# A change to a kernel

A Trainium2 kernel in raw Bass. Each change is traced through the code before it is run; then its result is given, and at the end why.

## The inputs

From the reference program:

~~~python
D_MODEL = 1024
BATCH = 1
SEQ = 128
DEPTH = 1
DEC_BATCH = 1
DEC_SEQ = 512
PAST_LEN = 256
GRID_W = 64
D_ATTN = D_MODEL // 2
HEAD_DIM = 64
N_HEADS_A = D_ATTN // HEAD_DIM
WIN_ROWS = 8
WIN_COLS = 16
D_POOL = D_MODEL // 4
POOL_WINDOWS = (2, 4, 8, 16)
POOL_GROUP_DIM = D_POOL // len(POOL_WINDOWS)
D_CONV = D_MODEL // 4
CONV_WIDTH = 31
D_MIX = D_ATTN + D_POOL + D_CONV
D_IN = 3 * D_ATTN + D_POOL + 2 * D_CONV
N_EXPERTS = 16
N_GROUPS = 4
EXPERTS_PER_GROUP = N_EXPERTS // N_GROUPS
TOP_K = 2
D_FF = 512
EPS = 1e-6
kernel_name = "hybrid_natten_pool_conformer_moe_diffusion_step"
_drawn_inputs = setup_inputs
def setup_inputs(seed: int = 0) -> dict:
    key = jax.random.key(seed)
    ks = jax.random.split(key, 32)
    def nrm(k, shape, s):
        return jax.random.normal(k, shape, jnp.float32) * s
    return {
        "x_prompt": nrm(ks[0], (BATCH, SEQ, D_MODEL), 1.0),
        "x_sample": nrm(ks[1], (DEC_BATCH, DEC_SEQ, D_MODEL), 1.0),
        "cache_k": nrm(ks[2], (DEC_BATCH, DEPTH, PAST_LEN, N_HEADS_A, HEAD_DIM), 1.0),
        "cache_v": nrm(ks[3], (DEC_BATCH, DEPTH, PAST_LEN, N_HEADS_A, HEAD_DIM), 1.0),
        "c": nrm(ks[4], (DEC_BATCH, D_MODEL), 1.0),
        "c_ctx": nrm(ks[5], (D_MODEL,), 1.0),
        "w_ada": nrm(ks[6], (DEPTH, D_MODEL, 6 * D_MODEL), 0.5 * D_MODEL ** -0.5),
        "b_ada": nrm(ks[7], (DEPTH, 6 * D_MODEL), 0.02),
        "norm1_g": 1.0 + nrm(ks[8], (DEPTH, D_MODEL), 0.1),
        "norm2_g": 1.0 + nrm(ks[9], (DEPTH, D_MODEL), 0.1),
        "w_in": nrm(ks[10], (DEPTH, D_MODEL, D_IN), D_MODEL ** -0.5),
        "w_out": nrm(ks[11], (DEPTH, D_MIX, D_MODEL), D_MIX ** -0.5),
        "rpb": nrm(ks[12], (DEPTH, N_HEADS_A, 2 * WIN_ROWS - 1, 2 * WIN_COLS - 1), 0.1),
        "pool_w": nrm(ks[13], (DEPTH, len(POOL_WINDOWS), POOL_GROUP_DIM, POOL_GROUP_DIM), POOL_GROUP_DIM ** -0.5),
        "pool_scale": 1.0 + nrm(ks[14], (DEPTH, D_POOL), 0.1),
        "conv_w": nrm(ks[15], (DEPTH, CONV_WIDTH, D_CONV), CONV_WIDTH ** -0.5),
        "conv_b": nrm(ks[16], (DEPTH, D_CONV), 0.02),
        "conv_ln_g": 1.0 + nrm(ks[17], (DEPTH, D_CONV), 0.1),
        "conv_ln_b": nrm(ks[18], (DEPTH, D_CONV), 0.02),
        "conv_pw_w": nrm(ks[19], (DEPTH, D_CONV, D_CONV), D_CONV ** -0.5),
        "conv_pw_b": nrm(ks[20], (DEPTH, D_CONV), 0.02),
        "w_router": nrm(ks[21], (D_MODEL, N_EXPERTS), D_MODEL ** -0.5),
        "b_router": nrm(ks[22], (N_EXPERTS,), 0.01),
        "moe_w_gate": nrm(ks[23], (DEPTH, N_EXPERTS, D_MODEL, D_FF), D_MODEL ** -0.5),
        "moe_w_up": nrm(ks[24], (DEPTH, N_EXPERTS, D_MODEL, D_FF), D_MODEL ** -0.5),
        "moe_w_down": nrm(ks[25], (DEPTH, N_EXPERTS, D_FF, D_MODEL), D_FF ** -0.5),
        "final_g": 1.0 + nrm(ks[26], (D_MODEL,), 0.1),
    }
def setup_inputs(seed=0):
    import zlib
    import numpy as np
    out = dict(_drawn_inputs(seed))
    spreads = {}
    factors = {'cache_k': 3.01,
     'rpb': 8.0,
     'pool_scale': 2.688,
     'conv_b': 6.061,
     'conv_ln_g': 2.879,
     'conv_ln_b': 6.258,
     'conv_pw_b': 8.0}
    for name, (base, spread) in spreads.items():
        noise = np.random.default_rng([zlib.crc32(name.encode()), seed]).standard_normal(out[name].shape)
        drawn = base * np.exp(spread * noise) if base else spread * noise
        out[name] = __import__('jax').numpy.asarray(drawn.astype(out[name].dtype))
    for name, factor in factors.items():
        out[name] = (out[name] * factor).astype(out[name].dtype)
    return out
~~~

## The kernel

This version passes the check below. Parts that the changes do not touch are left out, as marked.

~~~python
from contextlib import ExitStack
import numpy as np
import concourse.bass as bass
from concourse import mybir
from concourse.alu_op_type import AluOpType as ALU
ACT = mybir.ActivationFunctionType
F32 = mybir.dt.float32
U32 = mybir.dt.uint32
I32 = mybir.dt.int32
AX = mybir.AxisListType
P = 128
D = 1024
# ... lines 13 to 16 left out
TT = NTOK // P
ROWS, COLS = 8, 64
G, GC = 8, 8
H, DH = 8, 64
DA = H * DH
# ... lines 22 to 49 left out
CW = [("ident", P), ("tri", P), ("ones", P), ("iota", P), ("tok", TT), ("tie", 16),
      ("edge", 32), ("invw", 2), ("cols2", 2), ("mask", 3 * 256), ("thr", 8)]
# ... lines 52 to 66 left out
    _o += _w
NCW = _o
def shape_constants():
    c = np.zeros((P, CWID), np.float32)
    def put(name, v):
        c[:, CO[name][0]:CO[name][1]] = v
    p = np.arange(P)
    put("ident", np.eye(P))
    put("tri", p[:, None] < p[None, :])
    put("ones", 1.0)
    put("iota", p[None, :])
    put("tok", p[:, None] + P * np.arange(TT)[None, :])
    put("tie", (np.arange(4)[None, :] < np.arange(4)[:, None]).reshape(1, 16))
    e = np.ones((P, 2, 2, 8))
    w_of = np.array([[2, 4], [8, 16]])
    for ch in range(2):
        for half in range(2):
            w = w_of[ch, half]
            for i in range(8):
                e[64 * half:64 * half + 64, ch, 0, i] = w / min(w, i + w // 2)
                e[64 * half:64 * half + 64, ch, 1, i] = w / min(w, 8 - i + w // 2)
    put("edge", e.reshape(P, 32))
# ... lines 89 to 97 stand in the diff
        kcol = (2 * t - 1 + gk) * 8 + kc
        cs = np.clip(qcol - WC // 2, 0, COLS - WC)
        ok = (kcol[None] >= cs[:, None]) & (kcol[None] < cs[:, None] + WC) & (kcol[None] >= 0) & (kcol[None] < COLS)
        m[:, v] = np.where(ok, 0.0, NEG)
    put("mask", m.reshape(P, 768))
    return c
def fill_plan():
    plan = [(("vec",), "D")]
    plan += [(("xT", i, h), "AD"[h]) for i in range(TT) for h in range(2)]
    for j in (0, 2):
        plan += [(("ada", j), "A"), (("adT", j), "A")]
    plan += [(("cw",), "D")]
    for j in (1, 3):
        plan += [(("ada", j), "A"), (("adT", j), "A")]
    plan += [(("pa", m), "A") for m in range(4)] + [(("pac",), "A"), (("ada", 4), "A")]
    plan += [(("g", m), "A") for m in range(2)] + [(("gc",), "A"), (("adT", 4), "A"), (("ada", 5), "A")]
    plan += [(("q", m), "A") for m in range(4)] + [(("qc",), "A"), (("adT", 5), "A"), (("ada", 6), "A")]
    plan += [(("ck", i), "A") for i in range(2)]
    plan += [(("k", m), "A") for m in range(4)] + [(("kc",), "A"), (("adT", 6), "A"), (("ada", 7), "A")]
    plan += [(("mu",), "D"), (("muc",), "D")]
    plan += [(("v", m), "A") for m in range(2)] + [(("var",), "D"), (("varc",), "D")]
    plan += [(("v", m), "A") for m in range(2, 4)] + [(("vc",), "A"), (("adT", 7), "A"), (("ada", 8), "A")]
# ... lines 120 to 142 left out
PAIRS = 4 * H
# ... lines 144 to 152 left out
LAST = {3: ("pac",), 4: ("gc",), 0: ("qc",), 1: ("kc",), 2: ("vc",)}
# ... lines 154 to 163 left out
def build(nc, t):
# ... lines 165 to 187 left out
    ss = sb("ss", [P, 3, TT])
# ... lines 189 to 193 left out
    def K(name):
        return cst[:, CO[name][0]:CO[name][1]]
    def V(name):
        return (vecT if name in dict(VR) else cwT)[:, VO[name][0]:VO[name][0] + VO[name][1]]
    ident = K("ident")
    hT = ra[:, :].rearrange("p (k n) -> p k n", k=KD)
    bc = ra[:, 0:4096].rearrange("p (b n) -> p b n", b=4)
    cuts, o = [], 0
    for n in (4 * NTOK, 4 * 640, 4 * PAST, 4 * NCTX, 4 * 520, 520, 2 * 520, 512, H * 256, 1024, 2048, 1024):
        cuts.append(rb[:, o:o + n])
        o += n
    assert o <= 16984
    qT, kT, kcT, kpT = (v.rearrange("p (m n) -> p m n", m=4) for v in cuts[0:4])
    vl = cuts[4].rearrange("p (j h e) -> p j h e", j=4, h=H)
    vp = cuts[5].rearrange("p (h e) -> p h e", h=H)
    vc = cuts[6].rearrange("p (j h e) -> p j h e", j=2, h=H)
    at = cuts[7]
    raw = cuts[8].rearrange("p (h r w) -> p h r w", h=H, r=8)
    bm = cuts[9].rearrange("p (b n) -> p b n", b=4)
    pr = cuts[10].rearrange("p (b n) -> p b n", b=4)
    pts = cuts[11].rearrange("p (b n) -> p b n", b=2)
    hT0 = cuts[9].rearrange("p (k n) -> p k n", k=KD)
    ckr = cuts[10][:, 0:1024].rearrange("p (j n) -> p j n", j=2)
# ... lines 217 to 221 left out
    before = rb[:, 13568 + 10 * NT:13568 + 10 * NT + (TT + 1) * NE]
# ... lines 223 to 228 left out
    yc = re[:, 0:e0].rearrange("p (m n) -> p m n", m=2)
    sg = re[:, e0:e1].rearrange("p (m n) -> p m n", m=2)
    acc = re[:, e1:e2].rearrange("p (m n) -> p m n", m=2)
    df = re[:, e2:e3].rearrange("p (m n) -> p m n", m=2)
    rs = re[:, 0:NTOK]
    mrow = re[0:64, 5312:5440]
    vrow, cwrow, rprow = re[:, 5000:5128], re[:, 5128:5256], re[:, 5256:5304]
    h2T = re[:, 0:5120].rearrange("p (k n) -> p k n", k=KD)
    xg = rc[:, 0:2048].rearrange("p (b n) -> p b n", b=2)
    xt = rc[:, 2048:4096].rearrange("p (b k n) -> p b k n", b=2, k=KD)
    hid = rc[:, 4096:5120].rearrange("p (b n) -> p b n", b=2)
    yo = re[:, 0:2048].rearrange("p (b n) -> p b n", b=2)
    gs = re[:, 2048:3072].rearrange("p (b n) -> p b n", b=2)
    hidT = re[:, 3072:4096].rearrange("p (b n) -> p b n", b=2)
    wset = [[slots[:, s, :] for s in EVEN], [odd[:, q, :] for q in range(3)]]
    fy = slots[:, :, :].rearrange("p a b -> p (a b)")[:, 0:2 * TT * D].rearrange("p (c k n) -> p c k n", c=TT, k=2)
    pa_, pb_ = ra[:, 4096:4416], ra[:, 4416:4736]
    rw = re[:, 5120:5440]
    S = {n: sem(n) for n in """cst_in vec_in cw_in small_in poolw_in cachek_in cachev_in rpb_in rpad_out rwin_out raw_in bc_in bc2_in
        psum_full evac_a evac_d cond_zero cond_ready ssq_ready ms_ready sqrt_ready xn_ready mod_ready h_ready h0_ready
        pads_ready rpad_ready ones_ready tap_done df_ready sq_ready sd_ready yn_ready
# ... lines 250 to 256 stand in the diff
    x_in = [sem(f"x_in{i}") for i in range(TT)]
    h2_out = [sem(f"h2_out{i}") for i in range(2)]
    xg_in = [sem(f"xg_in{i}") for i in range(2)]
    y_out = [sem(f"y_out{i}") for i in range(2)]
    fy_in = [sem(f"fy_in{i}") for i in range(TT)]
    def chained(eng, name):
        n = [0]
        def link(ins):
            n[0] += 1
            ins.then_inc(S[name], 1)
            eng.wait_ge(S[name], n[0])
        return link
    def filled(eng, *key):
        eng.wait_ge(S["psum_full"], NTH[key] + 1)
        return bank[BANK[key]]
# ... lines 272 to 280 stand in the diff
    def over_tiles(eng, body, over_body=None):
        for n in range(NE):
            body(n // 2, n % 2)
        eng.wait_ge(S["oi_ready"], 1)
        more = eng.value_load(oi[0:1, 0:1], min_val=0, max_val=MAXOV)
        for b in range(2):
            with eng.If(more > b):
                (over_body or body)(NE // 2, b)
        with eng.If(more > 2):
            with eng.Fori(NE // 2 + 1, NE // 2 + MAXOV // 2) as i:
                for b in range(2):
                    with eng.If(more > i * 2 + (b - NE)):
                        (over_body or body)(i, b)
                eng.nop()
    def turn(i, b):
        return 2 * i + b if isinstance(i, int) else NE
    def place(n):
        return VISIT[n] if n < NE else n
    def cap(n):
        return CAP[VISIT[n]] if n < NE else P
    def pieces(n):
        return {P: 1, 96: 6, 64: 2}[cap(n)]
    def stored(b, n):
        return 16 * sum(pieces(m) for m in range(b, min(n, NE), 2))
    def y_stored(i, b):
        if isinstance(i, int):
            return stored(b, 2 * i + b) + 16 * max(0, i - NE // 2)
        return i * 16 + (stored(b, NE) - 16 * (NE // 2))
    block = ctx.enter_context(nc.Block())
    @block.sync
    def _(sp):
        sp.dma_start(cst[:, :], t["consts"]).then_inc(S["cst_in"], 16)
# ... lines 313 to 321 stand in the diff
                sp.dma_start(pww[:, :, :], t["conv_pw_w"][0].rearrange("(k p) n -> p k n", p=P)).then_inc(S["small_in"], 16)
                sp.dma_start(wr[:, :, :], t["w_router"].rearrange("(k p) n -> p k n", p=P)).then_inc(S["small_in"], 16)
                sp.dma_start(br[:, :], t["b_router"].rearrange("(a n) -> a n", a=1).to_broadcast([P, NE])).then_inc(S["small_in"], 16)
            if n == 7:
                sp.dma_start(ckr[:, :, :], t["cache_k"][0, 0].rearrange("(j p) h e -> p j (h e)", p=P)).then_inc(S["cachek_in"], 16)
                for j in range(2):
                    sp.dma_start(vc[:, j, :, 0:DH], t["cache_v"][0, 0, j * P:(j + 1) * P]).then_inc(S["cachev_in"], 16)
            if BEFORE[n] is not None:
                sp.wait_ge(S["psum_full"], NTH[LOADS[BEFORE[n]][1]] + 1)
            kind, j = key
            if kind == "ada":
                src = t["w_ada"][0].rearrange("(k p) n -> p k n", p=P)[:, :, 512 * j:512 * j + 512]
            elif kind == "in":
                src = t["w_in"][0].rearrange("(k p) n -> p k n", p=P)[:, :, 512 * j:min(512 * j + 512, 2304)]
            else:
                src = t["w_out"][0].rearrange("(k p) n -> p k n", p=P)[:, 4 * j:4 * j + 4, :]
            if n == 9:
                sp.wait_ge(S["zeros_ready"], 1)
                for q in range(NE, BIG):
                    sp.dma_start(t["yd"][q * P:(q + 1) * P, :], cuts[11]).then_inc(S["zeros_out"], 16)
                for q in range(NE):
                    if CAP[q] < P:
                        sp.dma_start(t["yd"][q * P + CAP[q]:(q + 1) * P, :], cuts[11][0:P - CAP[q], :]).then_inc(S["zeros_out"], 16)
# ... lines 345 to 395 left out
            sp.wait_ge(S["gu_full"], tile * 2 + 2)
            load(b, 1, e)
            sp.wait_ge(S["y_full"], tile * 2 + 2)
            load(b, 2, e)
        for b in range(2):
            with sp.If(more > b):
                load_more(b, NE - 2 + b, b)
            store(b, NE - 2 + b)
        def over_pair(i):
            for b in range(2):
                with sp.If(more > i * 2 + (2 + b)):
                    load_more(b, i * 2 + (NE + b), i * 2 + (2 + b))
                with sp.If(more > i * 2 + b):
                    store(b, i * 2 + (NE + b))
                    sp.wait_ge(y_out[b], i * 16 + (stored(b, NE) + 16))
                    sp.sem_inc(S["over_stored"], 1)
        over_pair(0)
        with sp.If(more > 2):
            with sp.Fori(1, MAXOV // 2) as i:
                over_pair(i)
                sp.nop()
        for b in range(2):
# ... lines 418 to 434 stand in the diff
        sc = nc.scalar
        def evac(out, in_, func=ACT.Copy, last=True, **kw):
            ins = sc.activation(out, in_, func, **kw)
            if last:
                ins.then_inc(S["evac_a"], 1)
        o = 0
        for name, rows in VR:
            src = t[name]
            if len(src.shape) == 2:
                src = src[0]
            act.dma_start(vrow[o:o + rows, :], src.rearrange("(a p) -> a p", p=P)).then_inc(S["vec_in"], 16)
            o += rows
        emptied(act, "vec")
        act.wait_ge(S["cond_zero"], 1)
        sc.activation(cond[:, :, 0], V("c_ctx"), ACT.Silu)
        sc.activation(cond[:, :, 1], V("c"), ACT.Silu).then_inc(S["cond_ready"], 1)
        def ada(j):
            if j:
                filled(act, "adT", {2: 0, 1: 2, 3: 1}.get(j, j - 1))
            b = filled(act, "ada", j)
            evac(adr[:, :], b[:, 0:P])
        def adT(j):
            b = filled(act, "adT", j)
# ... lines 458 to 464 stand in the diff
        ins.then_inc(S["ssq_ready"], 1)
        act.wait_ge(S["ms_ready"], 1)
        sc.activation(ss[:, 1, :], ss[:, 0, :], ACT.Sqrt).then_inc(S["sqrt_ready"], 1)
        for i in range(TT):
            b = filled(act, "xT", i, 0)
            evac(hT[:, 0:4, i * P:(i + 1) * P], b[:, :].rearrange("p (k n) -> p k n", k=4))
        for j in (0, 2, 1, 3):
            ada(j)
            adT(j)
        act.wait_ge(S["pads_ready"], 2)
        for m in range(4):
            b = filled(act, "pa", m)
            dst = up[:, m, PADP:PADP + NLAT] if m < 2 else yc[:, m - 2, HALO:HALO + NLAT]
            evac(group(dst), ungroup(b[:, :]))
        b = filled(act, "pac")
        four = b[:, :].rearrange("p (m n) -> p m n", m=4)
        evac(up[:, :, CTXP + PADP:CTXP + PADP + NCTX], four[:, 0:2], last=False)
        evac(yc[:, :, CTXC + HALO:CTXC + HALO + NCTX], four[:, 2:4])
        ada(4)
        for m in range(2):
            b = filled(act, "g", m)
# ... lines 486 to 490 left out
        for m in range(4):
            b = filled(act, "q", m)
            evac(qT[:, m, 0:NLAT], b[:, :], scale=DH ** -0.5)
        b = filled(act, "qc")
        evac(qT[:, :, NLAT:NTOK], b[:, :].rearrange("p (m n) -> p m n", m=4), scale=DH ** -0.5)
# ... lines 496 to 506 left out
        b = filled(act, "kc")
# ... lines 508 to 511 left out
        def swish():
            act.wait_ge(S["yn_ready"], 1)
            for m in range(2):
                for dst, src in ((sg[:, m, 0:NLAT], acc[:, m, 0:NLAT]),
                                 (sg[:, m, NLAT:NTOK], acc[:, m, CTXC:CTXC + NCTX])):
                    ins = sc.activation(dst, src, ACT.Silu, scale=V("conv_ln_g")[:, m:m + 1], bias=V("conv_ln_b")[:, m:m + 1])
            ins.then_inc(S["act_ready"], 1)
        emptied(act, "muc")
        sc.activation(sg[:, :, 0:NLAT], acc[:, :, 0:NLAT], ACT.Square)
        sc.activation(sg[:, :, NLAT:NTOK], acc[:, :, CTXC:CTXC + NCTX], ACT.Square).then_inc(S["sq_ready"], 1)
        for j in range(4):
            b = filled(act, "v", j)
            evac(vl[:, j, :, 0:DH], b[:, :].rearrange("p (h e) -> p h e", h=H))
            if j == 2:
                emptied(act, "varc")
                sc.activation(rs, rs, ACT.Sqrt).then_inc(S["sd_ready"], 1)
        swish()
        b = filled(act, "vc")
        evac(vp[:, :, 0:DH], b[:, :].rearrange("p (h e) -> p h e", h=H))
# ... lines 531 to 534 left out
        for m in range(2):
            b = filled(act, "pl", m)
            evac(ungroup(mT[:, 4 + m, 0:NLAT]), group(b[:, :]), ACT.Identity, scale=V("pool_scale")[:, m:m + 1])
        b = filled(act, "plc")
        for m in range(2):
            evac(mT[:, 4 + m, NLAT:NTOK], b[:, m * P:(m + 1) * P], ACT.Identity, last=m == 1,
                 scale=V("pool_scale")[:, m:m + 1])
# ... lines 542 to 558 left out
        for i in range(STEPS):
            for u in (i, i + 1) if i < PAIRS and i % 2 == 0 else ():
# ... lines 561 to 563 left out
                sc.activation(pr[:, u % 4, 0:256], pr[:, u % 4, 0:256], ACT.Exp, bias=nmx)
# ... lines 565 to 573 left out
            if i > PAIRS and BESIDE.get(i - 1, "-")[0] == "Sc":
                j = BESIDE[i - 1][1]
                emptied(act, "Sc", j)
                sc.activation(pr[:, j, :], pr[:, j, :], ACT.Exp).then_inc(S["expc_done"], 1)
# ... lines 578 to 583 left out
        def rms2(i):
# ... lines 585 to 587 left out
            sc.activation(junk2, x[:, i, :], ACT.Square, accum_out=ss[:, 0, i:i + 1]).then_inc(S["ssq2_ready"], 1)
            act.wait_ge(S["ms2_ready"], i + 1)
            sc.activation(ss[:, 1, i:i + 1], ss[:, 0, i:i + 1], ACT.Sqrt).then_inc(S["sqrt2_ready"], 1)
# ... lines 591 to 596 left out
        for i in range(1, TT + LAG):
# ... lines 598 to 601 left out
            if i >= LAG:
                c = i - LAG
                if c == TT - LAG:
                    emptied(act, "lg", c - 1)
                    sc.activation(rw[:, 0:c * NE], rw[:, 0:c * NE], ACT.Sigmoid).then_inc(S["aff_ready"], 1)
                b = filled(act, "lg", c)
                evac(rw[:, c * NE:(c + 1) * NE], b[:, 0:NE], ACT.Copy if c < TT - LAG else ACT.Sigmoid)
        def xt_out(i, b):
# ... lines 610 to 612 left out
            sc.activation(xt[:, b, 0:4, 0:c], bank[0][:, :].rearrange("p (k n) -> p k n", k=4)[:, :, 0:c],
                          ACT.Copy).then_inc(S["xt_evac_a"], 1)
        def tiles(i, b):
# ... lines 616 to 618 left out
            w = 512 if c == P else 4 * c
            sc.activation(gs[:, b, 0:w], bank[2][:, 0:w], ACT.Silu).then_inc(S["silu_done"], 1)
            xt_out(i + b, 1 - b)
            act.wait_ge(S["hidT_full"], i * 4 + (2 * b + 1))
            ge(act, "y_full", i * 4 + (2 * b - 2))
            w = 128 if c == 64 else 256
            sc.activation(hidT[:, b, 0:w], bank[6][:, 0:w], ACT.Copy).then_inc(S["hidT_evac_a"], 1)
            act.wait_ge(S["y_full"], i * 4 + (2 * b + 1))
            ge(act, y_out[b], y_stored(i, b))
            w = 256 if c == 64 else 512
            sc.activation(yo[:, b, 0:w], bank[4][:, 0:w], ACT.Copy).then_inc(S["y_evac_a"], 1)
        xt_out(0, 0)
        over_tiles(act, tiles)
        def gate(c):
            act.wait_ge(fy_in[c], 32)
            sc.activation(fy[:, c, 0, :], fy[:, c, 0, :], ACT.Copy, scale=wts[:, 0, c:c + 1]).then_inc(S["first_ready"], 1)
        gate(0)
        gate(1)
        for d in range(TT):
            act.wait_ge(S["x2_ready"], d + 1)
            sc.activation(fy[:, d, 1, :], x[:, d, :], ACT.Square, accum_out=ss[:, 0, d:d + 1]).then_inc(S["ssq3_ready"], 1)
            if d + 2 < TT:
# ... lines 641 to 649 stand in the diff
        v = nc.vector
        def evac(out, in_):
            v.tensor_copy(out, in_).then_inc(S["evac_d"], 1)
        b = filled(dve, "vec")
        evac(vecT[:, :], b[:, 0:NVEC])
        dve.wait_ge(S["ssq_ready"], 1)
        v.tensor_scalar(ss[:, 0, :], ss[:, 0, :], 1.0 / D, EPS, ALU.mult, ALU.add).then_inc(S["ms_ready"], 1)
        dve.wait_ge(S["sqrt_ready"], 1)
        link(v.reciprocal(ss[:, 2, :], ss[:, 1, :]))
        for i in range(TT):
            if i >= 2:
                filled(dve, "xT", i - 2, 1)
            v.tensor_scalar(xn[:, i % 2, :], x[:, i, :], ss[:, 2, i:i + 1], None, ALU.mult).then_inc(S["xn_ready"], 1)
            if i >= 1:
                b = filled(dve, "xT", i - 1, 1)
                evac(hT[:, 4:8, (i - 1) * P:i * P], b[:, :].rearrange("p (k n) -> p k n", k=4))
        b = filled(dve, "xT", TT - 1, 1)
        evac(hT[:, 4:8, (TT - 1) * P:TT * P], b[:, :].rearrange("p (k n) -> p k n", k=4))
        b = filled(dve, "cw")
        evac(cwT[:, :], b[:, 0:NCW])
        emptied(dve, "xT", TT - 1, 0)
        emptied(dve, "xT", TT - 1, 1)
# ... lines 672 to 697 left out
        for key, a, w in (("var", 0, NLAT), ("varc", NLAT, NCTX)):
# ... lines 699 to 706 left out
        def norm(u):
# ... lines 708 to 718 left out
            v.tensor_tensor(dst, ob[:, :, 0:DH],
                            rw[:, 4 * u:4 * u + 4].unsqueeze(2).to_broadcast([P, 4, DH]), ALU.mult).then_inc(S["o_free"], 1)
        def prompt_scores(j):
# ... lines 722 to 725 left out
            v.tensor_tensor(pr[:, j, :].rearrange("p (h n) -> p h n", h=4), four,
                            st[:, 0, 4 * j:4 * j + 4].unsqueeze(2).to_broadcast([P, 4, P]),
                            ALU.subtract).then_inc(S["evac_d"], 1)
        def add_mixed(i, hf):
# ... lines 730 to 733 left out
            link(v.tensor_tensor(b[:, :], b[:, :], bc[:, 0 if i < 4 else 1, cols], ALU.mult))
            v.tensor_tensor(x[:, i, cols], x[:, i, cols], b[:, :], ALU.add).then_inc(S["evac_d"], 1)
        beside = {"Sc": prompt_scores, "wo": add_mixed}
        for i in range(STEPS):
            if i < PAIRS:
# ... lines 739 to 743 left out
                link(v.tensor_tensor_reduce(pr[:, i % 4, 0:256], b[:, 0:256], bm[:, i % 4, :], 1.0, st[:, 0, i:i + 1],
# ... lines 745 to 750 left out
        for i in range(TT):
# ... lines 752 to 758 left out
            v.tensor_scalar(ss[:, 0, i:i + 1], ss[:, 0, i:i + 1], 1.0 / D, EPS, ALU.mult, ALU.add).then_inc(S["ms2_ready"], 1)
            dve.wait_ge(S["sqrt2_ready"], i + 1)
            link(v.reciprocal(ss[:, 2, i:i + 1], ss[:, 1, i:i + 1]))
# ... lines 762 to 768 left out
            ins = v.scalar_tensor_tensor(h2[:, i % 2, :], x[:, i, :], ss[:, 2, i:i + 1],
                                         bc[:, 2, :] if i < 4 else bc2[:, 0, :], ALU.mult, ALU.mult)
# ... lines 771 to 785 left out
        def beats(values, groups, out):
            w = 16 * groups
            mine = values.rearrange("p (g e) -> p g e", g=groups).unsqueeze(3).to_broadcast([P, groups, 4, 4])
            other = values.rearrange("p (g e) -> p g e", g=groups).unsqueeze(2).to_broadcast([P, groups, 4, 4])
# ... lines 790 to 792 left out
            tie = K("tie").unsqueeze(1).to_broadcast([P, groups, 16])
# ... lines 794 to 800 left out
        link(v.tensor_tensor(sel[:, 0:early].rearrange("p (i e) -> p i e", i=TT - 1),
                             aff[:, 0:early].rearrange("p (i e) -> p i e", i=TT - 1),
                             br[:, :].unsqueeze(1).to_broadcast([P, TT - 1, NE]), ALU.add))
# ... lines 804 to 811 left out
        in_g = ing.unsqueeze(2).to_broadcast([P, TT * NG, EPG])
# ... lines 813 to 825 left out
        def pick(dst, vals):
            w = two.rearrange("p (k i e) -> p k i e", k=2, i=TT)
            link(v.tensor_tensor(w, hot.rearrange("p k (i e) -> p k i e", i=TT),
                                 vals.unsqueeze(1).to_broadcast([P, 2, TT, NE]), ALU.mult))
# ... lines 830 to 834 left out
        link(v.tensor_tensor(no_later, K("iota")[:, 0:NE].unsqueeze(1).to_broadcast([P, NE, NE]),
                             K("iota")[:, 0:NE].unsqueeze(2).to_broadcast([P, NE, NE]), ALU.is_le))
# ... lines 837 to 848 left out
        link(v.tensor_copy(base[:, 0:2], K("iota")[:, 0:2]))
        link(v.scalar_tensor_tensor(key, rows, float(NE), K("iota")[:, 0:NE], ALU.mult, ALU.subtract))
        link(v.tensor_tensor(pairs, key[:, 2:NE].unsqueeze(1).to_broadcast([P, 14, 14]),
                             key[:, 2:NE].unsqueeze(2).to_broadcast([P, 14, 14]), ALU.is_gt))
# ... lines 853 to 861 left out
        link(v.tensor_tensor(over5, excess.unsqueeze(2).to_broadcast([P, NE, 5]),
                             K("thr")[:, 0:5].unsqueeze(1).to_broadcast([P, NE, 5]), ALU.is_gt))
        link(v.tensor_reduce(nov, over5, AX.X, ALU.add))
        sums = room[:, 336:592].rearrange("p (e f) -> p e f", f=NE)
        link(v.tensor_tensor(sums, nov.unsqueeze(1).to_broadcast([P, NE, NE]),
# ... lines 867 to 871 left out
        link(v.tensor_tensor(hits, hot.rearrange("p k (i e) -> p (k i) e", e=NE).unsqueeze(1).to_broadcast([P, 3, 2 * TT, NE]),
                             tab.unsqueeze(2).to_broadcast([P, 3, 2 * TT, NE]), ALU.mult))
# ... lines 874 to 878 left out
        link(v.tensor_tensor(over4, ov.rearrange("p k i -> p (k i)").unsqueeze(2).to_broadcast([P, 2 * TT, 4]),
                             K("thr")[:, 1:5].unsqueeze(1).to_broadcast([P, 2 * TT, 4]), ALU.is_ge))
# ... lines 881 to 892 left out
        link(v.tensor_tensor(th, K("iota")[:, 0:NT].unsqueeze(1).unsqueeze(1).to_broadcast([P, 2, TT, NT]),
                             til.unsqueeze(3).to_broadcast([P, 2, TT, NT]), ALU.is_equal))
        v.tensor_tensor(th, th, K("tok").unsqueeze(1).unsqueeze(3).to_broadcast([P, 2, TT, NT]),
                        ALU.mult).then_inc(S["tiles_hot"], 1)
        for k in range(2):
            v.tensor_tensor(rowhot[:, k * TT:(k + 1) * TT, :], K("iota").unsqueeze(1).to_broadcast([P, TT, P]),
                            row[:, k].unsqueeze(2).to_broadcast([P, TT, P]), ALU.is_equal).then_inc(S["rows_hot"], 1)
# ... lines 900 to 904 left out
        jj = K("iota")[:, 0:MAXOV].unsqueeze(2).to_broadcast([P, MAXOV, NE])
        def row16(ap):
            return ap.unsqueeze(1).to_broadcast([P, MAXOV, NE])
# ... lines 908 to 911 left out
        link(v.tensor_tensor(tv, tv, row16(K("iota")[:, 0:NE]), ALU.mult))
        link(v.tensor_reduce(names[:, 1:1 + MAXOV], tv, AX.X, ALU.add))
        link(v.tensor_tensor(pairs, K("iota")[:, 2:NE].unsqueeze(2).to_broadcast([P, 14, 14]),
                             base[:, 2:NE].unsqueeze(1).to_broadcast([P, 14, 14]), ALU.is_equal))
        link(v.tensor_tensor(pairs, pairs, K("iota")[:, 2:NE].unsqueeze(1).to_broadcast([P, 14, 14]), ALU.mult))
# ... lines 917 to 933 left out
            c = cap(turn(i, b))
            dve.wait_ge(S["silu_done"], i * 2 + (b + 1))
            dve.wait_ge(S["gu_full"], i * 4 + (2 * b + 2))
            ge(dve, "hidT_full", i * 4 + (2 * b - 2))
            for cols in {P: (slice(0, 256), slice(256, 512)), 96: (slice(0, 256), slice(256, 384)),
                         64: (slice(0, 128), slice(128, 256))}[c]:
                v.tensor_tensor(hid[:, b, cols], gs[:, b, cols], bank[3][:, cols], ALU.mult).then_inc(S["hid_done"], 1)
            dve.wait_ge(S["hidT_full"], i * 4 + (2 * b + 2))
            ge(dve, "y_full", i * 4 + (2 * b - 2))
            a, w = {P: (256, 256), 96: (256, 128), 64: (128, 128)}[c]
            v.tensor_copy(hidT[:, b, a:a + w], bank[7][:, 0:w]).then_inc(S["hidT_evac_d"], 1)
            xt_out(i + b, 1 - b)
            dve.wait_ge(S["y_full"], i * 4 + (2 * b + 2))
            ge(dve, y_out[b], y_stored(i, b))
            a, w = (256, 256) if c == 64 else (512, 256 if c == 96 else 512)
            v.tensor_copy(yo[:, b, a:a + w], bank[5][:, 0:w]).then_inc(S["y_evac_d"], 1)
        xt_out(0, 0)
        over_tiles(dve, tiles)
        def mean_square(c):
            dve.wait_ge(S["ssq3_ready"], c + 1)
            v.tensor_scalar(ss[:, 0, c:c + 1], ss[:, 0, c:c + 1], 1.0 / D, EPS, ALU.mult, ALU.add).then_inc(S["ms3_ready"], 1)
# ... lines 955 to 960 stand in the diff
            link(v.scalar_tensor_tensor(fy[:, c, 0, :], fy[:, c, 1, :], wts[:, 1, c:c + 1], fy[:, c, 0, :],
                                        ALU.mult, ALU.add))
            if c >= 1:
                mean_square(c - 1)
            link(v.tensor_tensor(fy[:, c, 0, :], fy[:, c, 0, :], bc[:, 0 if c < 4 else 1, :], ALU.mult))
# ... lines 966 to 983 stand in the diff
            if len(src.shape) == 2:
                src = src[0]
            o = VO[name][0]
            pool.dma_start(cwrow[o:o + rows, :], src.rearrange("(a p) -> a p", p=P)).then_inc(S["cw_in"], 16)
        g.memset(poolw[:, :, :], 0.0).then_inc(S["rpad_ready"], 1)
        g.memset(vl[:, :, :, DH:DH + 1], 1.0)
        g.memset(vc[:, :, :, DH:DH + 1], 1.0)
        g.memset(vp[:, :, DH:DH + 1], 1.0).then_inc(S["ones_ready"], 1)
        g.memset(rc[:, 0:2 * LP], 0.0).then_inc(S["pads_ready"], 1)
        g.memset(cuts[11], 0.0).then_inc(S["zeros_ready"], 1)
        pool.wait_ge(S["rpad_ready"], 1)
        for q in range(4):
            a, m = 64 * (q % 2), q // 2
            pool.dma_start(poolw[a:a + 64, m, a:a + 64], t["pool_w"][0, q]).then_inc(S["poolw_in"], 16)
        pool.wait_ge(S["rpb_in"], 16)
        pool.dma_start(t["rpad"], rprow[0:120, :]).then_inc(S["rpad_out"], 16)
        filled(pool, "xT", TT - 1, 1)
        g.memset(re[:, 0:e0], 0.0).then_inc(S["pads_ready"], 1)
        def modulation(vec, a=0, n=KD):
            emptied(pool, "adT", 2 * vec + (a + n) // 4 - 1)
            m = mod[:, vec, :, a:a + n]
            def both(rows):
                return rows.unsqueeze(1).to_broadcast([P, 2, n])
            ins = g.tensor_tensor(m, m, both(V("b_ada")[:, 8 * vec + a:8 * vec + a + n]), ALU.add)
            if vec in (1, 4):
                link(ins)
                link(g.tensor_scalar(m, m, 1.0, None, ALU.add))
                ins = g.tensor_tensor(m, m, both(V("norm1_g" if vec == 1 else "norm2_g")[:, a:a + n]), ALU.mult)
            ins.then_inc(S["mod_ready"], 1)
        pool.wait_ge(S["evac_d"], 1)
        for a in (0, 4):
            modulation(0, a, 4)
            modulation(1, a, 4)
        pool.wait_ge(S["h_ready"], KD)
        g.tensor_copy(hT0[:, :, 0:64], hT[:, :, NLAT - 64:NLAT])
# ... lines 1019 to 1032 stand in the diff
            p = slice(64 * half, 64 * half + 64)
            for a, b, w in seg:
                link(g.tensor_scalar(df[p, m, b:b + w], src[p, m, a:a + w], K("invw")[p, m:m + 1], None, ALU.mult))
        pool.wait_ge(S["cst_in"], 16)
        link(g.tensor_tensor(s1[:, :, 1:LP], up[:, :, 0:LP - 1], up[:, :, 1:LP], ALU.add))
        mean(s1, 0, 0)
        link(g.tensor_tensor(s2[:, :, 2:LP - 1], s1[:, :, 1:LP - 2], s1[:, :, 3:LP], ALU.add))
        mean(s2, 0, 1)
        link(g.tensor_tensor(s1[:, :, 4:LP - 3], s2[:, :, 2:LP - 5], s2[:, :, 6:LP - 1], ALU.add))
        mean(s1, 1, 0)
        link(g.tensor_tensor(s2[:, :, 8:LP - 7], s1[:, :, 4:LP - 11], s1[:, :, 12:LP - 3], ALU.add))
        mean(s2, 1, 1)
        edge = K("edge").rearrange("p (m s n) -> p m s n", m=2, s=2)
        for a, b, w in seg:
            link(g.tensor_tensor(df[:, :, b:b + 8], df[:, :, b:b + 8], edge[:, :, 0, :], ALU.mult))
            link(g.tensor_tensor(df[:, :, b + w - 8:b + w], df[:, :, b + w - 8:b + w], edge[:, :, 1, :], ALU.mult))
            ins = g.tensor_tensor(df[:, :, b:b + w], df[:, :, b:b + w], up[:, :, a:a + w], ALU.subtract)
        ins.then_inc(S["df_ready"], 1)
        modulation(2)
        modulation(3)
        emptied(pool, "vc")
        pool.dma_start(t["new_v"][0, 0], vp[:, :, 0:DH]).then_inc(S["vcache_out"], 16)
        emptied(pool, "ko")
        pool.dma_start(t["new_k"][0, 0].rearrange("n h e -> n (h e)"), at).then_inc(S["kcache_out"], 16)
        def row(vec, who):
            r = (2 * vec + who) * KD
            return t["modr"][r:r + KD, :].rearrange("a b -> (a b)").unsqueeze(0).to_broadcast([P, D])
        pool.wait_ge(S["raw_in"], 16 * 16)
        for s in range(PAIRS):
            if s >= 4:
# ... lines 1063 to 1071 stand in the diff
            if s == 16:
                modulation(5)
            if s == 22:
                emptied(pool, "modT")
                pool.dma_start(t["modr"], mrow).then_inc(S["mrow_out"], 16)
            if s == 25:
                pool.wait_ge(S["mrow_out"], 16)
                for q, (vec, who) in enumerate(((0, 1), (0, 0), (2, 1), (1, 1))):
                    pool.dma_start(bc[:, q, :], row(vec, who)).then_inc(S["bc_in"], 16)
        emptied(pool, "aT", 4)
        for q, vec in enumerate((2, 1)):
            pool.dma_start(bc2[:, q, :], row(vec, 0)).then_inc(S["bc2_in"], 16)
        for i in range(TT):
            if i < TT - 1:
                pool.wait_ge(S["hn_ready"], i + 1)
                g.tensor_tensor(h2[:, i % 2, :], h2[:, i % 2, :], bc[:, 3, :], ALU.add).then_inc(S["h2_ready"], 1)
                pool.wait_ge(S["h2_ready"], i + 1)
            else:
                pool.wait_ge(S["h2_last"], 1)
            pool.dma_start(t["h2d"][i * P:(i + 1) * P, :], h2[:, i % 2, :]).then_inc(h2_out[i % 2], 16)
        for q, src in enumerate((row(3, 1), row(3, 0), t["final_g"].rearrange("(a n) -> a n", a=1).to_broadcast([P, D]))):
            pool.dma_start(bc[:, q, :], src).then_inc(S["bcend_in"], 16)
# ... lines 1094 to 1098 left out
            if isinstance(tile, int):
                c, at_n = cap(tile), slice(place(tile), place(tile) + 1)
            g.tensor_copy(gi[:, b:b + 1], ridx[:, at_n]).then_inc(S["gi_ready"], 1)
            pool.wait_ge(S["gi_ready"], tile + 1)
            pool.sem_inc(S["gi_seen"], 1)
            g.indirect_dma_start(xg[0:c, b, :], None, t["h2d"],
                                 bass.IndirectOffsetOnAxis(ap=gi[0:c, b:b + 1], axis=0)).then_inc(xg_in[b], 16)
        gather(0, 0)
        gather(1, 1)
        def tiles(i, b):
            pool.wait_ge(S["xt_full"], i * 4 + (2 * b + 2))
            gather(b, i * 2 + (2 + b))
        def overflow(i, b):
            tiles(i, b)
            pool.wait_ge(xg_in[b], i * 16 + 32)
            pool.sem_inc(S["xg_seen"], 1)
        over_tiles(pool, tiles, overflow)
        for b in range(2):
            pool.wait_ge(xg_in[b], 16 * (NE // 2 + 1))
        pool.wait_ge(S["moe_stored"], 1)
        for c in range(TT):
# ... lines 1120 to 1129 stand in the diff
        mm = nc.tensor.matmul
        def take(*key):
            n = NTH[key]
            if key in ASIDE:
                if key[1] == 3:
                    emptied(pe, key[0], 1)
            elif n >= RING:
                emptied(pe, *PLAN[n - RING][0])
            return bank[BANK[key]]
        def give(ins):
            ins.then_inc(S["psum_full"], 1)
        def slot(*key):
            n = LOADNO[key]
            pe.wait_ge(w_slot[SLOT[n]], 16 * SLOT[:n + 1].count(SLOT[n]))
            return slots[:, SLOT[n], :]
        def transposes(key, tiles):
            b = take(*key)
            for q, ap in enumerate(tiles):
                ins = nc.tensor.transpose(b[:, q * P:(q + 1) * P], ap, ident)
            give(ins)
        pe.wait_ge(S["vec_in"], 16 * len(VR))
        pe.wait_ge(S["cst_in"], 16)
# ... lines 1152 to 1218 left out
        project(0, "q", "qc")
# ... lines 1220 to 1224 left out
        project(1, "k", "kc")
        adT(6)
        ada(7)
        def channel_sums(key, pieces):
            b = take(key)
            for m, ap in enumerate(pieces):
                ins = mm(b[:, 0:ap.shape[1]], K("ones"), ap, start=m == 0, stop=m == 1)
# ... lines 1232 to 1237 left out
        for j in range(5):
# ... lines 1239 to 1243 left out
            if j == 1:
                pe.wait_ge(S["sq_ready"], 1)
                channel_sums("var", [sg[:, m, 0:NLAT] for m in range(2)])
# ... lines 1247 to 1305 left out
        for i in range(STEPS):
            if i < PAIRS and i % 2 == 0:
                tile, h = i // H, i % H
# ... lines 1309 to 1321 left out
            if 4 <= i < PAIRS + 4:
                s = i - 4
                tile, h = s // H, s % H
# ... lines 1325 to 1371 left out
        mm(b[:, 0:n], K("tri"), sel2, start=True, stop=True)
        give(mm(b[:, n:2 * n + NE], K("ones"), before, start=True, stop=True))
# ... lines 1374 to 1485 left out
_INS = ["x_prompt", "x_sample", "cache_k", "cache_v", "c", "c_ctx", "w_ada", "b_ada", "norm1_g", "norm2_g", "w_in",
        "w_out", "rpb", "pool_w", "pool_scale", "conv_w", "conv_b", "conv_ln_g", "conv_ln_b", "conv_pw_w",
        "conv_pw_b", "w_router", "b_router", "moe_w_gate", "moe_w_up", "moe_w_down", "final_g"]
_OUTS = [("y_prompt", (1, NCTX, D)), ("y_sample", (1, NLAT, D)), ("new_k", (1, 1, NCTX, H, DH)),
         ("new_v", (1, 1, NCTX, H, DH))]
_SCRATCH = [("h2d", (NTOK, D)), ("yd", (BIG * P, D)), ("modr", (64, P)), ("rpad", (120, 48)), ("rwin", (8, H, 8, 48))]
# ... lines 1492 to 1508 left out
~~~

## The check

Each version is built for the chip and then run in the instruction-level simulator with its race detector on. The run must end, and the outputs must be finite and agree with the reference within bounds. A version can fail by a data race, a semaphore race, a deadlock, NaN or inf, wrong values, a read of memory that it has not written, or a refusal by the build. The simulator fills memory that was never written with NaN and refuses most reads of bytes that still belong to an earlier tile.

## Change 1, to the kernel above

~~~diff
--- before.py
+++ after.py
@@ -89,9 +89,9 @@
     put("invw", 1.0 / w_of.T[p // 64])
     put("cols2", 0.0)
     put("thr", P * np.arange(8)[None, :])
-    gq, qc = p // 64, p % 8
+    gq, qc = p // 64, p % 64 // 8
     k = np.arange(256)
-    gk, kc = k // 64, k % 8
+    gk, kc = k // 64, k % 64 // 8
     m = np.zeros((P, 3, 256))
     for v, t in enumerate((0, 1, 3)):
         qcol = (2 * t + gq) * 8 + qc
@@ -250,7 +250,7 @@
         act_ready bm_ready smax_done pv_done o_free expc_done mrow_out kcache_out vcache_out
         ssq2_ready ms2_ready sqrt2_ready hn_ready h2_ready h2_last aff_ready tiles_hot rows_hot route_ready ridx_ready oi_ready
         xt_full xt_evac_a xt_evac_d gu_full silu_done hid_done hidT_full hidT_evac_a hidT_evac_d y_full y_evac_a y_evac_d bcend_in
-        first_ready x2_ready ssq3_ready ms3_ready sqrt3_ready rms3_ready xn3_ready out_ready last_ready out_done
+        first_ready x2_ready ssq3_ready ms3_ready sqrt3_ready rms3_ready out_ready out_done
         zeros_ready zeros_out moe_stored over_stored gi_seen xg_seen gi_ready dve_chain pool_chain act_chain""".split()}
     w_slot = [sem(f"w_slot{i}") for i in range(3)]
     w_odd = [sem(f"w_odd{i}") for i in range(3)]
@@ -272,9 +272,11 @@
     def emptied(eng, *key):
         eng.wait_ge(S["evac_a" if WHO[key] == "A" else "evac_d"], TURN[key])
     def group(ap):
-        return ap.rearrange("p (r g c) -> p g r c", r=ROWS, g=G)
+        return ap.rearrange("p (r g c) -> p g c r", r=ROWS, g=G)
     def ungroup(ap):
-        return ap.rearrange("p (g r c) -> p g r c", r=ROWS, g=G)
+        return ap.rearrange("p (g c r) -> p g c r", r=ROWS, g=G)
+    def tile_rows(ap):
+        return ap.rearrange("(r i c) d -> i c r d", r=ROWS, i=TT - 1)
     def ge(eng, s, n):
         if not (isinstance(n, int) and n <= 0):
             eng.wait_ge(S[s] if isinstance(s, str) else s, n)
@@ -313,9 +315,7 @@
         for n, (key, _) in enumerate(LOADS):
             for i in range(TT) if n == 0 else ():
                 if i < 4:
-                    for g in range(2):
-                        sp.dma_start(x[64 * g:64 * g + 64, i, :],
-                                     t["x_sample"][0].rearrange("(r g c) d -> g r c d", r=ROWS, g=G)[2 * i + g]).then_inc(x_in[i], 16)
+                    sp.dma_start(x[:, i, :], tile_rows(t["x_sample"][0])[i]).then_inc(x_in[i], 16)
                 else:
                     sp.dma_start(x[:, 4, :], t["x_prompt"][0]).then_inc(x_in[4], 16)
             if n == 6:
@@ -418,17 +418,12 @@
             sp.wait_ge(y_out[b], stored(b, NE))
         sp.sem_inc(S["moe_stored"], 1)
         for c in range(TT):
-            if c < TT - 1:
-                sp.wait_ge(S["out_ready"], c + 1)
-            else:
-                sp.wait_ge(S["last_ready"], 1)
+            sp.wait_ge(S["out_ready"], c + 1)
             if c < 4:
-                for g in range(2):
-                    sp.dma_start(t["y_sample"][0].rearrange("(r g c) d -> g r c d", r=ROWS, g=G)[2 * c + g],
-                                 fy[64 * g:64 * g + 64, c, 1, :]).then_inc(S["out_done"], 16)
+                sp.dma_start(tile_rows(t["y_sample"][0])[c], fy[:, c, 1, :]).then_inc(S["out_done"], 16)
             else:
                 sp.dma_start(t["y_prompt"][0], fy[:, c, 1, :]).then_inc(S["out_done"], 16)
-        sp.wait_ge(S["out_done"], 16 * 9)
+        sp.wait_ge(S["out_done"], 16 * TT)
     @block.scalar
     def _(act):
         link = chained(act, "act_chain")
@@ -458,7 +453,7 @@
             evac(mod[:, j // 2, :, 4 * (j % 2):4 * (j % 2) + 4],
                  b[:, 0:P].rearrange("p (q s) -> p s q", q=4)[:, 0:2, :])
         for i in range(TT):
-            act.wait_ge(x_in[i], 32 if i < 4 else 16)
+            act.wait_ge(x_in[i], 16)
             ins = sc.activation(junk, x[:, i, :], ACT.Square, accum_out=ss[:, 0, i:i + 1])
             if i < TT - 1:
                 link(ins)
@@ -641,9 +636,6 @@
                 gate(d + 2)
             act.wait_ge(S["ms3_ready"], d + 1)
             sc.activation(ss[:, 1, d:d + 1], ss[:, 0, d:d + 1], ACT.Sqrt).then_inc(S["sqrt3_ready"], 1)
-            if d < TT - 1:
-                act.wait_ge(S["rms3_ready"], d + 1)
-                sc.activation(fy[:, d, 1, :], x[:, d, :], ACT.Copy, scale=ss[:, 2, d:d + 1]).then_inc(S["xn3_ready"], 1)
     @block.vector
     def _(dve):
         link = chained(dve, "dve_chain")
@@ -955,6 +947,10 @@
         def inverse(c):
             dve.wait_ge(S["sqrt3_ready"], c + 1)
             v.reciprocal(ss[:, 2, c:c + 1], ss[:, 1, c:c + 1]).then_inc(S["rms3_ready"], 1)
+        def finished(c):
+            dve.wait_ge(S["rms3_ready"], c + 1)
+            v.scalar_tensor_tensor(fy[:, c, 1, :], x[:, c, :], ss[:, 2, c:c + 1], bc[:, 2, :],
+                                   ALU.mult, ALU.mult).then_inc(S["out_ready"], 1)
         dve.wait_ge(S["bcend_in"], 16 * 3)
         for c in range(TT):
             dve.wait_ge(S["first_ready"], c + 1)
@@ -966,18 +962,18 @@
             if c >= 1:
                 inverse(c - 1)
             v.tensor_tensor(x[:, c, :], x[:, c, :], fy[:, c, 0, :], ALU.add).then_inc(S["x2_ready"], 1)
+            if c >= 1:
+                finished(c - 1)
         mean_square(TT - 1)
         inverse(TT - 1)
-        dve.wait_ge(S["rms3_ready"], TT)
-        v.scalar_tensor_tensor(fy[:, TT - 1, 1, :], x[:, TT - 1, :], ss[:, 2, TT - 1:TT], bc[:, 2, :],
-                               ALU.mult, ALU.mult).then_inc(S["last_ready"], 1)
+        finished(TT - 1)
     @block.gpsimd
     def _(pool):
         link = chained(pool, "pool_chain")
         g = nc.gpsimd
         g.memset(cond[:, :, :], 0.0).then_inc(S["cond_zero"], 1)
         link(g.memset(rprow[0:120, :], 0.0))
-        pool.dma_start(rprow[0:120, 8:8 + 31], t["rpb"][0].rearrange("h a b -> (h a) b")).then_inc(S["rpb_in"], 16)
+        pool.dma_start(rprow[0:120, 0:31], t["rpb"][0].rearrange("h a b -> (h a) b")).then_inc(S["rpb_in"], 16)
         pool.dma_start(cwrow[0:2 * TAPS, :], t["conv_w"][0].rearrange("k (m p) -> (k m) p", p=P)).then_inc(S["cw_in"], 16)
         for name, rows in VR2:
             src = t[name]
@@ -1019,14 +1015,19 @@
         g.tensor_copy(hT0[:, :, 64:128], hT[:, :, 0:64]).then_inc(S["h0_ready"], 1)
         pool.wait_ge(S["rpad_out"], 16)
         rp = t["rpad"].rearrange("(h a) w -> h a w", h=H)
+        flat = t["rwin"].rearrange("q h a w -> (q h a w)")
+        pool.wait_ge(S["zeros_ready"], 1)
+        pool.dma_start(flat[0:8].unsqueeze(0), cuts[11][0:1, 0:8]).then_inc(S["rwin_out"], 16)
+        pool.dma_start(flat[16400:24576].rearrange("(a b) -> a b", a=8), cuts[11][0:8, 0:1022]).then_inc(S["rwin_out"], 16)
         for qr in range(ROWS):
-            pool.dma_start(t["rwin"][qr], rp[:, 7 - qr:15 - qr, :]).then_inc(S["rwin_out"], 16)
-        pool.wait_ge(S["rwin_out"], 16 * ROWS)
+            pool.dma_start(flat[8 + 2048 * qr:8 + 2048 * qr + 2048].rearrange("(h a w) -> h a w", h=H, a=8),
+                           rp[:, 7 - qr:15 - qr, 0:32]).then_inc(S["rwin_out"], 16)
+        pool.wait_ge(S["rwin_out"], 16 * (ROWS + 2))
         for gq in range(2):
             for qc in range(GC):
                 a = 15 - 8 * gq - qc
-                pool.dma_start(cuts[8][64 * gq + qc:64 * gq + 64:8, :].rearrange("p (n w) -> p n w", w=32),
-                               t["rwin"].rearrange("q h a w -> q (h a) w")[:, :, a:a + 32]).then_inc(S["raw_in"], 16)
+                pool.dma_start(cuts[8][64 * gq + 8 * qc:64 * gq + 8 * qc + 8, :],
+                               flat[a:a + 16384].rearrange("(q n) -> q n", q=ROWS)).then_inc(S["raw_in"], 16)
         emptied(pool, "pac")
         seg = ((PADP, 0, NLAT), (CTXP + PADP, NLAT, NCTX))
         def mean(src, m, half):
@@ -1063,9 +1064,9 @@
                 pool.wait_ge(S["smax_done"], s - 3)
             tile, h = s // H, s % H
             var = (0, 1, 1, 2)[tile]
-            g.tensor_tensor(bm[:, s % 4, :].rearrange("p (g r c) -> p g r c", g=4, r=8),
-                            raw[:, h, :, :].rearrange("p r (g c) -> p g r c", g=4),
-                            K("mask")[:, 256 * var:256 * var + 256].rearrange("p (g r c) -> p g r c", g=4, r=8),
+            g.tensor_tensor(bm[:, s % 4, :].rearrange("p (g c r) -> p g c r", g=4, r=8),
+                            raw[:, h, :, :].rearrange("p r (g c) -> p g c r", g=4),
+                            K("mask")[:, 256 * var:256 * var + 256].rearrange("p (g c r) -> p g c r", g=4, r=8),
                             ALU.add).then_inc(S["bm_ready"], 1)
             if s == 11:
                 modulation(4)
@@ -1120,10 +1121,6 @@
             for k in range(2):
                 g.indirect_dma_start(fy[:, c, k, :], None, t["yd"],
                                      bass.IndirectOffsetOnAxis(ap=slot_u[:, k, c:c + 1], axis=0)).then_inc(fy_in[c], 16)
-        pool.wait_ge(S["bcend_in"], 48)
-        for c in range(TT - 1):
-            pool.wait_ge(S["xn3_ready"], c + 1)
-            g.tensor_tensor(fy[:, c, 1, :], fy[:, c, 1, :], bc[:, 2, :], ALU.mult).then_inc(S["out_ready"], 1)
         pool.wait_ge(S["vcache_out"], 16)
     @block.tensor
     def _(pe):
~~~

### Trace

1. Hunks in order.
- `shape_constants`: `qc` and `kc` become `p % 64 // 8` and `k % 64 // 8`, which alters the `mask` constant.
- Semaphore list: `last_ready` and `xn3_ready` are removed.
- `group`/`ungroup`: order (g, r, c) becomes (g, c, r). `tile_rows` is new.
- Sync loads: one DMA per sample tile into `x[:, i, :]`, `x_in[i]` +16.
- Sync stores: all tiles wait on `out_ready`. There is one DMA per tile, and the total is `16 * TT`.
- Scalar: the `x_in` wait is 16, and the final Copy with `scale=` and the `rms3_ready` wait go.
- Vector: `finished(c)` is new and runs for every tile.
- GpSimd start: the rpb row starts at column 0 instead of 8.
- GpSimd bias windows: `flat` view of `rwin`, two zero fills, eight row writes, sixteen window reads into `cuts[8]`.
- GpSimd bias add: the views of `bm`, `raw` and the mask are reordered.
- GpSimd end: the `bcend_in` wait and the final multiply go.

2. Is the token order consistent? `"(r i c) d -> i c r d"` with r=8, i=4 gives 16 columns per tile, so partition = 8*c + r with c = 8*gq + qc. That is p = 64*gq + 8*qc + r, so `p % 64 // 8` is qc. Across tiles the column index is 64*g + 8*c + r, which is `ungroup`'s "(g c r)". `group` reads natural (r g c) as g c r, so both sides are [128, 8, 8, 8]. The `hT0` copies take whole 64-column groups, so they do not depend on the order inside a group. The DMA pairs [16, 8, 1024] with [128, 1024], 131072 elements on each side. The old line paired [8, 8, 1024] with [64, 1024], so this split of partitions is a form the builder takes.

3. Do the `x_in` counts meet? One DMA adds 16 for i = 0, 2 and 4 alike, and the wait is `act.wait_ge(x_in[i], 16)`. The total on `out_done` is five DMAs, 80, and `16 * TT` with TT = 5 is 80. Both hold on the printed lines.

4. Does the output tail order itself? For c=0, DVE adds `x` and posts `x2_ready` 1. ACT waits for it, writes Square into `fy[:, 0, 1, :]` and posts `ssq3_ready`. At c=1, `mean_square(0)` waits for `ssq3_ready`, ACT's Sqrt waits for `ms3_ready` 1, `inverse(0)` waits for `sqrt3_ready` 1, and `finished(0)` waits for `rms3_ready` 1. Its write of `fy[:, 0, 1, :]` therefore follows ACT's write. At the last tile `mean_square(4)`, `inverse(4)` and `finished(4)` follow in turn. The reciprocal is read by another DVE instruction, and the Trainium skill's VectorE page says the DRAIN does not make a same-engine read-after-write safe and names a semaphore among the cures. `dve.wait_ge(S["rms3_ready"], c + 1)` supplies it.

5. Who covers the removed GpSimd wait on `bcend_in`? `dve.wait_ge(S["bcend_in"], 16 * 3)` stands before the loop, so `bc[:, 2, :]` is in place for `finished`. The only printed poster of `out_ready` is now DVE, once per tile in order, and the sync engine waits for 1 to 5. Neither deleted semaphore name remains in a printed line. `scalar_tensor_tensor` has fp32 SBUF operands and a [P, 1] scalar, the form already used for `h2`.

6. Are the bias indices right? A row of `rpad` now holds 31 values at 0:31 and zero after them, from the memset of `rprow`. `rpad[..., 0:32]` is written at flat address 8 + 2048*qr + 256*h + 32*kr + j. The window read takes a + 2048*q + 256*h + 32*kr + w, so j = a + w - 8 = w + 7 - 8*gq - qc. The old address, with the row shifted by 8, gave the same relative column. Where j is below 0 or above 31 the word read lies outside that row, in a neighbouring row where there is one. A permitted key lies within 15 columns of its query, so j is in 0..30 for every unmasked entry. Stray finite values only meet the mask's `NEG`.

7. Is the write side synchronised? `zeros_ready` is waited before `cuts[11]` is sent out. There are ten DMAs on `rwin_out`, two fills and eight rows, and the wait is `16 * (ROWS + 2)` = 160, the full total, so every one has landed. The row DMAs follow `rpad_out` 16. The sixteen reads make `raw_in` 256, equal to `16 * 16`. Each destination is eight partitions by 2048 elements, from 64*gq + 8*qc, covering all 128 partitions once.

8. Are all read addresses written? The buffer has 8*8*8*48 = 24576 elements. First fill: 0..7. Row writes: qr=0 covers 8..2055, qr=3 covers 6152..8199, and qr=7 covers 14344..16391. Second fill: `flat[16400:24576]`, 8176 elements = 8 x 1022. Together they leave 16392..16399 with no writer.

9. Is that gap read? The window is `flat[a:a + 16384]` with `a = 15 - 8 * gq - qc`. First trip, gq=0, qc=0: a=15, addresses 15..16398, which includes 16392..16398, seven unwritten words. A middle trip, gq=0, qc=6: a=9, ending at 16392, one unwritten word. At qc=7, a=8 ends at 16391, clean. The last trip, gq=1, qc=7: a=0 ends at 16383, clean. So seven of the sixteen DMAs touch the hole, starting with the very first. Before the change each `rwin[qr]` was written whole, so this is new.

10. What follows from the gap? For a=15 the words land at q=7, n = 2041..2047, which is h=7, kr=7, w=25..31, partition 7. The add `raw + mask` does not hide them: NaN plus `NEG` is NaN, so `bm` for head 7 carries it at each tile. From there it enters the softmax row of head 7. Whether `rwin` is handed over already filled is decided in left-out lines 1492 to 1508. The printed name is `_SCRATCH`, and the only printed writers of `rwin` are the ten DMAs.

11. Remaining places. The views in the bias add are "p g c r" on all three operands, [128, 4, 8, 8], with `raw` stepping 8, 1, 32 inside its partition, so they agree. Reuse of `cuts[11]` as `pts` is behind the `rwin_out` wait, then `raw_in` and `bm_ready`, as far as those fills go.

12. Weighing. Layout, counts and the output tail hold. The one fault is certain on every schedule: the first window DMA reads `rwin` words 16392..16398, which no printed line writes. It is met at that read, before any arithmetic; the same words would otherwise surface as NaN in head 7's scores. The forecast is a read of never-written memory, with NaN as the alternative name for it.

Verdict before the run: it reads memory that it has not written, or goes out of bounds (chance of passing: 7 in 100).

### Result

The version produced NaN or inf.

~~~text
NonfiniteError: scratch_rwin has 7 nan elements, 0.042724609375%
~~~

## Trying a fix

Steps 8 to 10 found this fault. The 7 nan elements of `scratch_rwin` are words 16392..16398, read by the window with a=15; 7 of its 16384 elements is 0.042724609375%. The second fill starts at 16400 and must start at 16392, where the row writes end.

~~~diff
--- before.py
+++ after.py
@@ -1019,5 +1019,5 @@
         pool.wait_ge(S["zeros_ready"], 1)
         pool.dma_start(flat[0:8].unsqueeze(0), cuts[11][0:1, 0:8]).then_inc(S["rwin_out"], 16)
-        pool.dma_start(flat[16400:24576].rearrange("(a b) -> a b", a=8), cuts[11][0:8, 0:1022]).then_inc(S["rwin_out"], 16)
+        pool.dma_start(flat[16392:24576].rearrange("(a b) -> a b", a=8), cuts[11][0:8, 0:1023]).then_inc(S["rwin_out"], 16)
         for qr in range(ROWS):
             pool.dma_start(flat[8 + 2048 * qr:8 + 2048 * qr + 2048].rearrange("(h a w) -> h a w", h=H, a=8),
~~~

The fill now holds 24576 - 16392 = 8184 words, 8 rows of 1023, within the 1024 columns of `cuts[11]`. It starts exactly where the row write of qr=7 ends, so `rwin` has neither a hole nor two writers of one word. The number of DMAs stays ten and the wait stays 160. What remains is a second fault hidden behind the early stop, likely in a left-out line that still assumes the old token order; the printed lines show none. Chance of passing: 85 in 100.

The patched version passed the check.

The pass bears out the cause: with the fill from 16392, all sixteen windows read written words, and no second fault showed. The possible fault that the forecast placed in a left-out line was a guess. The patch cures the hole and adds no order; the ten DMAs and the wait for 160 stay, and no part of the change is given up. The printed lines show no other place to mend. The patched version was not run on a chip.

## Why change 1 failed

The check fills never-written memory with NaN, so each word that a window reads needs a writer, whatever the semaphore counts. Before the change the eight DMAs into `t["rwin"][qr]` wrote 3072 elements each, all 24576 of the buffer, and no window could meet an unwritten word.

On a chip the result is not run. The stray words sit at partition 7, w = 25 to 31, at column distance 17 to 23, which the mask sets to `NEG`; the other six windows also reach only masked places, at distance 17 and beyond. A small finite leftover would probably vanish, but a NaN or inf would survive the add. The printed code does not settle which it would be.

The trace in hindsight. Steps 8 and 9 decided it, and their ranges hold when recounted: the windows that touch the hole are those with a from 9 to 15. Step 10 left open whether left-out code fills `rwin` beforehand; the message settles that the words were NaN when read, and its n, w and partition figures hold. Step 12 forecast a read of never-written memory and gave NaN as the alternative name; the check reported it under that second name. The patched version passed with that one fill changed, so the layout, the counts and the output tail raised no fault in the check.

To carry over. When a change re-lays a scratch buffer as flat pieces with shifted windows, list the end of each written piece against the start of the next, and the first and last elements that any window reads. A fill start past the previous piece's end leaves a hole if nothing else writes those words, and a window that reaches the hole reads unwritten memory even where every semaphore count holds.
